# Hybrid attention and state-space block with gated merge and output projection

A Trainium2 kernel in Tile, and a series of changes to it. Each change is traced through the code, then its result is given.

The kernel streams its weights in units of 1024 columns, mostly through the ring tag `w`, splits weights and activations into high and low float32r parts, and multiplies them on TensorE into PSUM banks of the tags `g`, `m1` and `m2`. Wide products run in `gemm_pair`, which handles most row blocks directly and the blocks listed in `S_QUADS` with seven products, taking extra weight buffers from a `room` or from the ring. The state-space branch comes first, then `v`, sixteen attention heads, the `ga` gate, the attention projection `attend`, and the output projection with its final norm. Deferred work is queued by `after` and called at `tick()` or, for some calls, inside `gemm_a`, so it lands among the units of later products. Large buffers share the single-slot tags of pool `big`, such as `yo1a` and `xm`, and Tile orders accesses and hands each slot on when the earlier tile is done.

## The inputs

The reference program's inputs, by name, type and shape:

~~~text
x: float32 [1, 256, 2048]
norm_w: float32 [1, 2048]
w_in: float32 [1, 2048, 22592]
conv_w: float32 [1, 4, 6144]
conv_b: float32 [1, 6144]
dt_bias: float32 [1, 64]
a_log: float32 [1, 64]
d_skip: float32 [1, 64]
ssm_norm_w: float32 [1, 4096]
w_attn_branch: float32 [1, 2048, 2048]
w_ssm_branch: float32 [1, 4096, 2048]
w_out: float32 [1, 2048, 2048]
final_norm_w: float32 [2048]
~~~

## The kernel

This version passes the check below. Parts that the changes do not touch are left out, as marked.

~~~python
from contextlib import ExitStack, nullcontext
import numpy as np
import concourse.bass as bass
import concourse.tile as tile
from concourse import mybir
from concourse._compat import with_exitstack
F32 = mybir.dt.float32
F32R = mybir.dt.float32r
AF = mybir.ActivationFunctionType
ALU = mybir.AluOpType
PSUM = bass.MemoryType.PSUM
P = 128
S = 256
D = 2048
NH = 16
INNER = 4096
GROUPS = 8
SH = 64
EPS = 1e-6
KT = D // P
UNIT = 1024
UK = 8
UB = 2
SCALE = float(P) ** -0.5
L_AHEAD = 120
M_AHEAD = 200
T_LAGS = 1, 1
W_BUFS, H_BUFS = 5, 4
N_WARM = 4
X_CUTS = ((0, 1), (1, 2), (2, 4), (4, 6), (6, 8), (8, 10))
N_FINE = 4
N_ACT_X = 1
DT_LAG, CB_LAG, TURN_LAG, GT_LAG, Y_LAG, S_LAG, M_LAG = 2, 5, 3, 2, 11, 2, 2
Y_AFTER = 0, 0
GS_BEFORE = {0: (0, 1), 4: (2,)}
A_ORDERS = {0: (0, 1, 2, 4, 3, 6, 5, 7), 2: (0, 2, 1, 4, 3, 6, 5, 7)}
V_ORDERS = {0: (0, 1, 2, 4, 3, 5, 6, 7), 2: (0, 2, 1, 4, 3, 5, 6, 7)}
G_ORDERS = {c: (0, 2, 1, 4, 3, 5, 6, 7) for c in (0, 2)}
O_LEFT = {0: {0: (0, 3), 4: (1, 5)}, 2: {}}
O_ORDERS = {0: (0, 1, 2, 4, 3, 6, 5, 7), 2: None}
RX_UNITS = {c: 16 + c for c in range(1, 8)}
NEG = -1.0e30
S_QUADS = {
    ("ssm", 0): (5, 7, 8, 10, 11, 13), ("ssm", 2): (3, 5, 7, 8, 10, 11, 13),
    ("v", 0): (2, 4, 5, 6), ("v", 2): (2, 4, 5, 6), ("ga", 0): (2, 4, 5, 6), ("ga", 2): (2, 4, 5, 6),
    ("attn", 0): (2, 4, 6), ("attn", 2): (2, 4, 6), ("out", 0): (3, 5), ("out", 2): (3, 5),
}
SX_Y = S_QUADS[("ssm", 2)]
Y_SPARE = {q: int(q in S_QUADS[("ssm", 0)] and q in S_QUADS[("ssm", 2)]) for q in SX_Y}
SX_X = (2, 4, 5, 6)
O_BEHIND = 7, 14, 15, 17
SUMS_ATT = [(t, q) for t in [(n, c) for n in ("ga", "attn", "out") for c in (0, 2)] for q in S_QUADS[t]]
ATT_QUADS = sorted({*S_QUADS[("attn", 0)], *S_QUADS[("attn", 2)]})
SUMS_SSM = [(t, q) for t in (("ssm", 0), ("ssm", 2), ("v", 0), ("v", 2)) for q in S_QUADS[t]]
SUM_UNITS = 2, 9, 16
LEFT_EVERY, ATT_EVERY = 11, 4
SUM_LAG = 3
ROOM_SSM = 4
OFF_Q, OFF_K, OFF_V, OFF_ZA = 0, D, 2 * D, 3 * D
OFF_ZS = 4 * D
OFF_X = OFF_ZS + INNER
OFF_B = OFF_X + INNER
OFF_C = OFF_B + GROUPS * P
OFF_DT = OFF_C + GROUPS * P
OFF_GA = OFF_DT + SH
OFF_GS = OFF_GA + D
def weight_plan():
    plan = []
    def cols(tag, src, off, n_kt):
        plan.append((tag, "a", src, off, n_kt, P))
    def rows(tag, src, off, n_kt):
        plan.append((tag, "b", src, off, n_kt, 512))
    def pair(tag, src, off, n_kt):
        plan.append((tag, "p", src, off, n_kt, 1024))
    plan.append((("first", 0), "m", "w_in", (OFF_B, OFF_C, OFF_X, OFF_ZS), KT, 512))
    plan.append((("dt", 0), "a", "w_in", OFF_DT, KT, SH))
    for g in range(GROUPS):
# ... lines 78 to 96 left out
    for c in (0, 2):
        pair(("attn", c), "w_attn_branch", c * 512, KT)
    for c in (0, 2):
        pair(("out", c), "w_out", c * 512, KT)
    return plan
PLAN = weight_plan()
FIRST = {}
N_UNITS = 0
for _tag, _form, _src, _off, _nkt, _w in PLAN:
    FIRST[_tag] = N_UNITS
    N_UNITS += _nkt * _w // UNIT
def lay_weights(mats):
    out = np.empty((N_UNITS, P, UNIT), np.float32)
    for tag, form, src, off, n_kt, w in PLAN:
        if form == "m":
            m = np.concatenate([mats[src][:, o : o + P] for o in off], axis=1)
        else:
            m = mats[src][:, off : off + w]
        uk = UNIT // w
        n = n_kt // uk
        if form == "p":
            m = m.reshape(n // 2, 2, P, 2, 512)
            for q in range(n // 2):
# ... lines 120 to 123 left out
                else:
                    out[f : f + 2] = m[q].reshape(2, P, UNIT)
            continue
        out[FIRST[tag] : FIRST[tag] + n] = m.reshape(n, uk, P, w).transpose(0, 2, 1, 3).reshape(n, P, UNIT)
    return out
N_PK = 16 + 4 * 48 + 48 + 32 + 32 + 2
def lay_params(norm_w, conv_w, conv_b, ssm_norm_w, d_skip, dt_bias, a_log):
    pk = np.zeros((P, N_PK), np.float32)
    pk[:, 0:16] = norm_w.reshape(16, P).T
    pk[:, 16:208] = conv_w.reshape(4, 48, P).transpose(2, 0, 1).reshape(P, 192)
    pk[:, 208:256] = conv_b.reshape(48, P).T
    pk[:, 256:288] = ssm_norm_w.reshape(32, P).T
    pk[:64, 288:320] = d_skip.reshape(32, 2)[:, 0][None, :]
    pk[64:, 288:320] = d_skip.reshape(32, 2)[:, 1][None, :]
    pk[:SH, 320] = dt_bias
    pk[:SH, 321] = a_log
    return pk
N_CST = 384 * 3 + 128 * 3
# ... lines 142 to 161 left out
def hybrid_block(ctx: ExitStack, tc: tile.TileContext, wall, xt, x, pk_d, cst_d, fw_d, out):
# ... lines 163 to 165 left out
    lead = ctx.enter_context(tc.tile_pool(name="lead", bufs=1))
    big = ctx.enter_context(tc.tile_pool(name="big", bufs=1))
    stream = ctx.enter_context(tc.tile_pool(name="stream", bufs=4))
    cpool = ctx.enter_context(tc.tile_pool(name="const", bufs=1))
    dram = ctx.enter_context(tc.tile_pool(name="dram", bufs=1, space=bass.MemoryType.DRAM))
    ps = ctx.enter_context(tc.tile_pool(name="ps", bufs=1, space=PSUM))
    pk = lead.tile([P, N_PK], F32, name="pk", tag="pk")
    half = lead.tile([P, 2], F32, name="half", tag="half")
    a_neg = lead.tile([SH, 1], F32, name="a_neg", tag="a_neg")
    cw = lead.tile([P, 240], F32, name="cw", tag="cw")
    XT = big.tile([P, KT, 2 * S], F32R, name="XT", tag="xm")
    cst = cpool.tile([P, N_CST - 768], F32, name="cst", tag="cst")
# ... lines 178 to 183 left out
    def bank(tag, bufs, name):
        return ps.tile([P, 512], F32, name=name, tag=tag, bufs=bufs)
# ... lines 186 to 189 left out
    def behind_unit(n, f):
        on_unit.setdefault(n, []).append(f)
    def ring(name):
        return stream.tile([P, UNIT], F32, name=name, tag="w", bufs=W_BUFS)
    def spill(kept, key, name, src, shape):
        kept[key] = dram.tile([P, *shape], F32, name=name, tag=name)
        nc.sync.dma_start(kept[key], src)
    def sum_jobs(jobs, units, places):
        def get(tag, q, t, b11, behind):
            n = FIRST[tag] + 2 * q
            for dst, src in ((t, wall[n + 1]), (b11, wall[n, :, :512])):
                gp.tensor_copy(dst[:, 0:1], behind)
                nc.sync.dma_start(dst, src)
        def add(tag, q, t, b11, res, behind):
            gp.tensor_copy(res[:, 0:1], behind)
            ve.tensor_tensor(res[:, :512], t[:, :512], b11, ALU.subtract)
            ve.tensor_tensor(res[:, 512:], t[:, 512:], res[:, :512], ALU.subtract)
            spill(presum, (tag, q), f"t_{tag[0]}{tag[1]}_{q}", res, [UNIT])
        for n, ((tag, q), u) in enumerate(zip(jobs, units)):
            t, b11, res = places[n % len(places)]
            behind_unit(u, lambda behind, a=(tag, q, t, b11): get(*a, behind))
            behind_unit(u + SUM_LAG, lambda behind, a=(tag, q, t, b11, res): add(*a, behind))
    def load(n, cuts=(0, UNIT)):
        if n not in loaded:
            loaded[n] = stream.tile([P, UNIT], F32, name=f"w{n}", tag="w", bufs=W_BUFS)
        for a, b in zip(cuts, cuts[1:]):
            nc.sync.dma_start(loaded[n][:, a:b], wall[n, :, a:b])
    def unit(n, shape):
# ... lines 218 to 220 left out
        h = stream.tile([P, UNIT], F32R, name=f"h{n}", tag="h", bufs=H_BUFS)
        l = stream.tile([P, UNIT], F32R, name=f"l{n}", tag="l", bufs=H_BUFS)
        cuts = (0, UNIT // 2, UNIT) if n < N_FINE else (0, UNIT)
        with tc.high_priority(L_AHEAD) if n >= KT // UB else nullcontext():
            for a, b in zip(cuts, cuts[1:]):
# ... lines 226 to 231 left out
    def split(src, hi, lo, scale=1.0):
        ac.activation(hi, src, AF.Copy, scale=scale)
        if isinstance(scale, float):
            ve.tensor_tensor(lo, src, hi.bitcast(F32), ALU.subtract)
        else:
            ve.scalar_tensor_tensor(lo, src, scale, hi.bitcast(F32), ALU.mult, ALU.subtract)
    def blocks(t, c):
        return [t[:, i, (c + j) * 512 : (c + j + 1) * 512] for i in range(2) for j in range(2)]
    def kt_of(t, kt):
        return t[kt // 8][:, kt % 8, :] if isinstance(t, list) else t[:, kt, :]
    def two_kts(t, q):
        t, q = (t[q // 4], q % 4) if isinstance(t, list) else (t, q)
        return t[:, 2 * q : 2 * q + 2, :]
    now = [0]
    due = []
    def after(ticks, f, inside=0):
        due.append((now[0] + ticks + inside / 2, f))
    def run_due(until):
        while True:
            ready = [d for d in due if d[0] <= until]
            if not ready:
                break
            d = min(ready, key=lambda e: e[0])
            due.remove(d)
            d[1]()
    def tick(final=False):
        now[0] += 1
        run_due(float("inf") if final else now[0])
    def gemm_a(tag, xs_of, acc=None):
# ... lines 261 to 263 left out
        for u in range(KT // UK):
            h, l = unit(FIRST[tag] + u, (UK, P))
            for kk in range(UK):
                kt = u * UK + kk
                m = xs_of(kt)
                pe.matmul(acc, h[:, kk, :], m, start=(kt == 0), stop=False)
                if kt == 0:
                    run_due(now[0] + 0.5)
                pe.matmul(acc[:, S:], l[:, kk, :], m[:, :S], start=False, stop=(kt == KT - 1))
        return acc
    def gemm_dt(src):
# ... lines 275 to 281 left out
        for u, tag in enumerate("hl"):
            hl = stream.tile([P, UNIT], F32R, name=f"{tag}{n}", tag=tag, bufs=H_BUFS)
# ... lines 284 to 289 left out
            for kk in range(half_kt):
                kt = u * half_kt + kk
                pe.matmul(
                    acc, hl[:, kk].rearrange("p n m -> p (n m)"), kt_of(src, kt), start=(kt == 0), stop=(kt == KT - 1)
                )
        return acc
    def project(tag, acc=None):
        return gemm_a(tag, lambda kt: XT[:, kt, :], acc)
    def gemm_first(tag, prepare, load_on):
        name = f"{tag[0]}{tag[1]}"
        accs = [bank("g", 4, f"ps_{name}_{j}") for j in range(4)]
        for u in range(KT // UB):
# ... lines 302 to 307 left out
            for kk in range(UB):
                kt = u * UB + kk
                m = kt_of(yT, kt)
                for j, acc in enumerate(accs):
                    js = slice(j * P, (j + 1) * P)
                    pe.matmul(acc, h[:, kk, js], m, start=(kt == 0), stop=False)
                    pe.matmul(acc[:, S:], l[:, kk, js], m[:, :S], start=False, stop=(kt == KT - 1))
        return accs
    def evac(acc, out_ap, name, scale=1.0):
        lo = ev.tile([P, S], F32, name=f"lo_{name}", tag="lo", bufs=2)
        ac.activation(lo, acc[:, S:], AF.Copy, scale=scale)
        if scale == 1.0:
            ve.tensor_tensor(out_ap, acc[:, :S], lo, ALU.add)
        else:
            ve.scalar_tensor_tensor(out_ap, acc[:, :S], scale, lo, ALU.mult, ALU.add)
    def th_tile(name):
        if ev is ssm_pool[0]:
            return ev.tile([P, S], F32, name=f"th_{name}", tag="th", bufs=2)
        return lead.tile([P, S], F32, name=f"th_{name}", tag="pk")
    def half_silu(h, out_ap, name):
        th = th_tile(name)
        ac.activation(th, h, AF.Tanh)
        ve.scalar_tensor_tensor(out_ap, th, 1.0, h, ALU.add, ALU.mult)
    def gemm_b(tag, x_of, acc="g"):
        name = f"{tag[0]}{tag[1]}"
        accs = [bank(acc, 4 if acc == "g" else 2, f"ps_{name}_{i}") for i in range(2)]
        for u in range(KT // UB):
# ... lines 335 to 337 left out
            for kk in range(UB):
                kt = u * UB + kk
                x = x_of(kt)
                for i in range(2):
                    xh = x[:, i * P : (i + 1) * P]
                    xl = x[:, S + i * P : S + (i + 1) * P]
                    pe.matmul(accs[i], xh, h[:, kk], start=(kt == 0), stop=False)
                    pe.matmul(accs[i], xh, l[:, kk], start=False, stop=False)
                    pe.matmul(accs[i], xl, h[:, kk], start=False, stop=(kt == KT - 1))
        return accs
    def keep_left(key, x, spare, t):
        sx = t.bitcast(F32R).rearrange("p (e n s) -> p e n s", e=2, n=4)[:, :, spare:]
        turn_x(sx, t.rearrange("p (n m) -> p n m", n=2), x, spare)
        spill(lefts, key, f"sxd_{key[0]}{key[1]}", sx.bitcast(F32), [2, 4 - spare, P])
    def plain_unit(tag, q):
        return FIRST[tag] + 2 * max(n for n in range(q + 1) if n not in S_QUADS[tag])
    def new_sx(pool, bufs, spare, name):
        return pool.tile([P, 2, 4 - spare, P], F32R, name=f"sx_{name}", tag=f"sx{spare}", bufs=bufs)
    def fetch_left(kept, pool, bufs, key, x, spare, u):
        def get(behind):
            sx = new_sx(pool, bufs, spare, f"{key[0]}{key[1]}")
            gp.tensor_copy(sx[:, 0, 0, 0:1], behind)
            nc.sync.dma_start(sx.bitcast(F32), lefts[key])
            kept[key[1]] = left_parts(sx, x, spare)
        behind_unit(u, get)
    def left_parts(sx, x, spare):
        parts = [(sx[:, 0, n], sx[:, 1, n]) for n in range(4 - spare)]
        return [(x[:, 0, P:S], x[:, 0, S + P :])] + parts if spare else parts
# ... lines 366 to 380 left out
    def gemm_pair(tag, x_of, n_kt, sxs, swap, extra={}, close=1, order=None, room={}):
# ... lines 382 to 387 left out
        def banks(ts, s):
            return [bank(t, 4 if t == "g" else 2, f"{s}_{name}_{n}") for n, t in enumerate(ts)]
        def triple(acc, xh, xl, h, l, start, stop):
            pe.matmul(acc, xh, h, start=start, stop=False)
            pe.matmul(acc, xh, l, start=False, stop=False)
            pe.matmul(acc, xl, h, start=False, stop=stop)
        es = banks(e_tags, "ps")
        prods = []
        order = order or range(n_q)
        seven = [q for q in order if q in quads]
        for at, q in enumerate(order):
            tick()
# ... lines 400 to 404 left out
            if q not in quads:
# ... lines 406 to 412 left out
                for e, i, c in steps:
                    ae, k, h, l = e
                    triple(
                        es[2 * i + c], *ae[i][k], h[:, c], l[:, c],
                        start=(at == 0 and k == 0), stop=(at == n_q - 1 and e is ready[-1]),
                    )
                continue
            if not prods:
                prods = banks(p_tags, "pp")
            made = (tag, q) in presum
            def place(kind):
                if not room.get(kind):
                    t = ring(f"{kind}{n}")
                    return t[:, 512:] if kind == "wc" else t
                seats[kind] = seats.get(kind, -1) + 1
                return room[kind][seats[kind] % len(room[kind])]
            wa = ring(f"wa{n}")
            nc.sync.dma_start(wa, wall[n])
# ... lines 431 to 438 left out
            def hl(where, suffix, tags, bufs):
                return [
                    where.tile([P, UNIT], F32R, name=f"{t}{suffix}{n}", tag=t, bufs=bufs) for t in tags
                ]
            def part(src, h, l):
                ac.activation(h, src, AF.Copy)
                ve.tensor_tensor(l, src, h.bitcast(F32), ALU.subtract)
# ... lines 446 to 474 left out
        return es, prods
    def fold(prods, dst):
        d11, d12, d21, d22 = dst
        p1, p5, p6, p7 = prods
        ac.activation(d11, p1, AF.Copy)
        ac.activation(d22, p5, AF.Copy)
        ve.tensor_tensor(d12, p6, d11, ALU.add)
        ve.tensor_tensor(d21, p7, d12, ALU.add)
        ve.tensor_tensor(d12, d12, d22, ALU.add)
        ve.tensor_tensor(d22, d21, d22, ALU.add)
    def gates(tag, th, src, scales=(0.5, 0.5)):
        accs = gemm_b(tag, lambda kt: kt_of(src, kt))
        for i in range(2):
            ac.activation(th[:, i, tag[1] * 512 : tag[1] * 512 + 512], accs[i], AF.Tanh, scale=scales[i])
    def rsqrt_rows(sums, n, name):
        var = lead.tile([P, 2], F32, name=f"var_{name}", tag="var", bufs=1)
        ve.tensor_scalar(var, sums, 1.0 / n, EPS, ALU.mult, ALU.add)
        r = lead.tile([P, 2], F32, name=f"r_{name}", tag="rr", bufs=1)
        gp.tensor_tensor(r, var, half, ALU.pow)
        hr = lead.tile([P, 2], F32, name=f"hr_{name}", tag="hr", bufs=1)
        ve.tensor_scalar(hr, r, 0.5, None, ALU.mult)
        return r, hr
    def spread(r, name):
        diag = ev.tile([P, S], F32, name=f"diag_{name}", tag="eh", bufs=2)
        rb = bank("m2", 2, f"rb_{name}")
        for i in range(2):
            ve.tensor_scalar(diag[:, i * P : (i + 1) * P], ident, r[:, i : i + 1], None, ALU.mult)
            pe.matmul(rb[:, i * P : (i + 1) * P], ones, diag[:, i * P : (i + 1) * P], start=True, stop=True)
        return rb
    xr = big.tile([P, KT, S], F32, name="xr", tag="yo1a")
    early = big.tile([P, 13, S], F32, name="early", tag="yo1b")
    dts, rx = early[:SH, :12, :], early[:, 12, :]
    def half_kts(name, tag):
        return big.tile([P, KT // 2, 2 * S], F32R, name=name, tag=tag)
    yT = [half_kts(f"yT{n}", f"yo0{n}") for n in "ab"]
    ssq = cpool.tile([P, 2, S], F32, name="ssq", tag="ssq")
# ... lines 511 to 514 left out
    th_s = big.tile([P, 2, D], F32, name="th_s", tag="sgs")
    nc.sync.dma_start(pk[:, :KT], pk_d[:, :KT])
    for n, (a, b) in enumerate(X_CUTS):
        (nc.scalar if n < N_ACT_X else nc.sync).dma_start(xr[:, a:b, :], xt[:, a:b, :])
        if n < 2:
            load(0, (n * UNIT // 2, (n + 1) * UNIT // 2))
        elif n < 5:
            load(n - 1)
    ac.activation(a_neg, half[:SH, 0:1], AF.Exp)
    def split_x(kt):
        split(xr[:, kt], kt_of(yT, kt)[:, :S], kt_of(yT, kt)[:, S:], scale=pk[:, kt : kt + 1])
    def fetch(dst, src, behind):
        gp.tensor_copy(dst[:, 0:1], behind)
        nc.sync.dma_start(dst, src)
    def load_behind(n, behind):
        loaded[n] = ring(f"w{n}")
        fetch(loaded[n], wall[n], behind)
    behind_unit(0, lambda behind: load_behind(4, behind))
    def load_on(u):
        if u:
            load(u + 4)
        if u < 3:
            nc.sync.dma_start(xr[:, 2 * u + 10 : 2 * u + 12, :], xt[:, 2 * u + 10 : 2 * u + 12, :])
        if u == 3:
            nc.sync.dma_start(pk[:, KT:], pk_d[:, KT:])
    def x_block(n):
        return th_s[:, n // 2, n % 2 * D // 2 : (n % 2 + 1) * D // 2]
    def fetch_x(n, behind):
        fetch(x_block(n), x[n // 2 * P : (n // 2 + 1) * P, n % 2 * D // 2 : (n % 2 + 1) * D // 2], behind)
# ... lines 544 to 548 left out
    def later_rx(n):
        def copy(behind):
            rx_of[n] = rxs[:, n]
            gp.tensor_copy(rx_of[n][:, 0:1], behind)
            gp.tensor_copy(rx_of[n], rx)
        return copy
    def norm_x(c):
        cs = slice(2 * c, 2 * c + 2)
        r = rx_of.get(c, rx)
        ve.tensor_tensor(xr[:, cs], xr[:, cs], r.unsqueeze(1).to_broadcast([P, 2, S]), ALU.mult)
        for kt in range(2 * c, 2 * c + 2):
            split(xr[:, kt], XT[:, kt, :S], XT[:, kt, S:], scale=pk[:, kt : kt + 1])
    acum_d = dram.tile([SH, S], F32, name="acum_d", tag="acum_d")
    with tc.tile_pool(name="ssm", bufs=2) as sp:
        ev = sp
        ssm_pool.append(sp)
        for tag in ("lo", "eh", "th"):
            sp.tile([P, S], F32, name=f"first_{tag}", tag=tag, bufs=2)
        rxs = sp.tile([P, 12, S], F32, name="rxs", tag="gt", bufs=1)
        dtT = sp.tile([P, 2, SH], F32, name="dtT", tag="dtT", bufs=1)
        acT = sp.tile([P, 2, SH], F32, name="acT", tag="acT", bufs=1)
        crT = sp.tile([P, SH], F32, name="crT", tag="crT", bufs=1)
        part = sp.tile([P, 4], F32, name="part", tag="part", bufs=1)
        sums = sp.tile([P, 2], F32, name="sums", tag="sums", bufs=1)
        sp.tile([P, 16], F32, name="line_s", tag="line", bufs=1)
        def dt_sum(acc):
            hx, lx = dts[:, 6, :], dts[:, 7, :]
            ac.activation(hx, acc[:SH, S:], AF.Copy)
            ac.activation(lx, acc[SH:, :S], AF.Copy)
            ve.tensor_tensor(hx, acc[:SH, :S], hx, ALU.add)
            ve.tensor_tensor(hx, hx, lx, ALU.add)
        def dt_chain():
            used = []
            def tmp():
                used.append(0)
                return dts[:, len(used) - 1, :]
# ... lines 585 to 607 left out
            nc.sync.dma_start(acum_d, ac_t)
            after(DT_LAG, lambda: dt_turn(dt, ac_t))
        def dt_turn(dt, ac_t):
            tp = bank("m1", 2, "dt_tp")
            for i, src in enumerate((dt, ac_t)):
                for c in range(2):
                    o = (2 * i + c) * SH
                    pe.transpose(tp[:, o : o + SH], src[:, c * P : (c + 1) * P], ident[:SH, :SH])
            ve.tensor_copy(dtT, tp[:, 0:128].rearrange("p (c h) -> p c h", c=2))
            ve.tensor_copy(acT, tp[:, 128:256].rearrange("p (c h) -> p c h", c=2))
            lastb = bank("m2", 2, "lastb")
            pe.matmul(lastb[:, :SH], sel, acT[:, 0], start=True, stop=True)
            ve.tensor_tensor(crT, lastb[:, :SH], acT[:, 0], ALU.subtract)
        def collect(acc, name):
            raw = sp.tile([P, 260], F32, name=f"raw_{name}", tag="raw", bufs=3)
            gp.memset(raw[:, 0:4], 0.0)
            evac(acc, raw[:, 4:], name)
            return raw
        def conv(raw, ct, out_ap, name, late=False):
            if late:
                ve.tensor_tensor(raw[:, 4:], raw[:, 4:], rx_of[7], ALU.mult)
            h = ev.tile([P, S], F32, name=f"cv_{name}", tag="eh", bufs=2)
            ac.activation(h, raw[:, 4:], AF.Identity, scale=cw[:, 144 + ct : 145 + ct], bias=cw[:, 192 + ct : 193 + ct])
            for k in range(3):
                ve.scalar_tensor_tensor(
                    h, raw[:, 1 + k : 1 + k + S], cw[:, 48 * k + ct : 48 * k + ct + 1], h, ALU.mult, ALU.add
                )
            half_silu(h, out_ap, name)
        def make_cb(g, bt, ct_, cb):
            p = bank("m1", 2, f"cbp{g}")
            pe.matmul(p[:, :S], bt[:, :P], ct_, start=True, stop=True)
            pe.matmul(p[:, S : S + P], bt[:, P:], ct_[:, P:], start=True, stop=True)
            ve.tensor_tensor(cb, p[:, :384], mask3, ALU.mult)
        def decays(g, i, cb, state):
            if i == 0:
                state["gt"] = sp.tile([P, 8, 384], F32, name=f"gt{g}", tag="gt", bufs=1)
            t = 4 * g + i
            acb = sp.tile([P, 2, S], F32, name=f"acb{t}", tag="acb", bufs=1)
# ... lines 646 to 660 left out
        def turn(g, state):
            state["xdt"] = sp.tile([P, 2, 2, 4, 64], F32, name=f"xdt{g}", tag="xdt", bufs=1)
# ... lines 663 to 677 left out
        def scan(g, state):
# ... lines 679 to 691 left out
            for v, yp in enumerate(yps):
                after(Y_AFTER[v], lambda a=(2 * g + v, yp, state["xs"][v], state["zs"][v]): gather(*a))
        def gather(u, yp, xs, zs):
            if True:
                y1 = sp.tile([P, 2, S], F32, name=f"y1_{u}", tag="y1", bufs=1)
# ... lines 697 to 704 left out
                if u in (8, 12):
                    yT.append(half_kts(f"yT1{u}", "yo1a" if u == 8 else "yo1b"))
                for i in range(2):
                    t = 2 * u + i
                    split(y1[:, i], kt_of(yT, t)[:, :S], kt_of(yT, t)[:, S:], scale=nw[:, t : t + 1])
        def new_group(g):
            return (
                sp.tile([P, S], F32, name=f"bt{g}", tag="bt", bufs=1),
                sp.tile([P, S], F32, name=f"ct{g}", tag="ct", bufs=1),
                sp.tile([P, 384], F32, name=f"cb{g}", tag="cb", bufs=2),
            )
        def new_pair(u, name):
            return sp.tile([P, 2, S], F32, name=f"{name}{u}", tag=name, bufs=4)
# ... lines 718 to 725 left out
        def find_r():
            for n in range(4):
                ac.activation(x_block(n), x_block(n), AF.Square, accum_out=part[:, n : n + 1])
            ve.tensor_tensor(sums, part[:, 0:4:2], part[:, 1:4:2], ALU.add)
            r, hr = rsqrt_rows(sums, D, "x")
            hr_x.extend(hr[:, i : i + 1] for i in range(2))
            ve.tensor_copy(rx, spread(r, "x")[:, :S])
            ve.tensor_scalar(cw, pk[:, 16:256], 0.5, None, ALU.mult)
        def finish_z0():
            ve.tensor_tensor(zh0, zh0, rx_of[7], ALU.mult)
            half_silu(zh0, zh0, "z0")
        after(2, find_r)
        after(3, lambda: norm_x(0))
        for c, u in RX_UNITS.items():
            behind_unit(u, lambda behind, c=c: (later_rx(c)(behind), norm_x(c)))
# ... lines 741 to 746 left out
        ):
            after(ticks, f)
        after(12, lambda: make_cb(0, *group), 1)
        for c in GS_BEFORE[0]:
            gates(("gs", c), th_s, yT, hr_x)
        sums_at = big.tile([P, 4, UNIT], F32, name="sums_at", tag="yo1b")
# ... lines 753 to 758 left out
        def left_x(q, behind):
            gp.tensor_copy(at[:, 0:1], behind)
            keep_left(("x", q), two_kts(XT, q), 0, at)
        for n, q in enumerate(SX_X):
            behind_unit(begin + 3 + n * LEFT_EVERY, lambda behind, q=q: left_x(q, behind))
        for g in range(GROUPS):
            if g:
                for c in GS_BEFORE.get(g, ()):
                    gates(("gs", c), th_s, XT)
                group = new_group(g)
                conv(collect(project(("B", g)), f"B{g}"), 32 + g, group[0], f"B{g}")
                conv(collect(project(("C", g)), f"C{g}"), 40 + g, group[1], f"C{g}")
                after(CB_LAG, lambda a=(g, *group): make_cb(*a), 1)
            cb = group[2]
            state = {"xs": [first["xs"]], "zs": [first["zs"]]} if g == 0 else {"xs": [], "zs": []}
            for t in range(max(4 * g, 1), 4 * g + 4):
# ... lines 775 to 778 left out
                if t % 4 == 3:
                    gate = 4 * len(GS_BEFORE.get(g + 1, ()))
                    after(TURN_LAG + gate * 3 // 4, lambda a=(g, state): turn(*a))
                    y_lag = Y_LAG + gate
                    for k in range(4):
                        after(GT_LAG + k if k < 3 else y_lag - 2, lambda a=(g, k, cb, state): decays(*a))
                    after(y_lag, lambda a=(g, state): scan(*a), 1)
                    for q in (2 * g, 2 * g + 1):
                        if q in SX_Y:
                            after(
                                y_lag + 2 + Y_AFTER[1] + q % 2 * 3,
                                lambda q=q, g=g: keep_left(
# ... lines 791 to 797 left out
                zh = ev.tile([P, S], F32, name=f"zh{t}", tag="eh", bufs=2)
                evac(acc, zh, f"z{t}", scale=0.5)
                half_silu(zh, state["zs"][-1][:, i], f"z{t}")
        gates(("gs", 3), th_s, XT)
        tick(final=True)
    mul = ctx.enter_context(tc.tile_pool(name="mul", bufs=1))
    def scale_gate():
        tot = bank("m1", 2, "tot_y")
        for i in range(2):
            for n in range(2):
                pe.matmul(
                    tot[:, 2 * i : 2 * i + 2], ssq[:, n, i * P : (i + 1) * P], ones[:, 0:2],
                    start=(n == 0), stop=(n == 1),
                )
        _, hr = rsqrt_rows(tot[:, 0:4:2], INNER, "y")
        for i in range(2):
            ac.activation(th_s[:, i], th_s[:, i], AF.Identity, scale=hr[:, i : i + 1], bias=hr[:, i : i + 1])
    xk = ctx.enter_context(tc.tile_pool(name="xk", bufs=1))
    sx_of_x = {}
    for n, q in enumerate(SX_X[:1]):
        fetch_left(sx_of_x, xk, 1, ("x", q), two_kts(XT, q), 0, FIRST[("ssm", 2)] + 24 + 4 * n)
    def room_of(t, n_wt, n_wc):
        t = t.rearrange("p (n m) -> p n m", m=512)
        return {
            "wt": [t[:, 2 * n : 2 * n + 2].rearrange("p n m -> p (n m)") for n in range(n_wt)],
            "wc": [t[:, 2 * n_wt + n] for n in range(n_wc)],
        }
    with tc.tile_pool(name="xp", bufs=1) as xp:
        sxs = {}
        ssm_room = room_of(xp.tile([P, ROOM_SSM * 512], F32, name="room_s", tag="room"), 0, ROOM_SSM)
        for q in SX_Y:
            fetch_left(sxs, xp, sum(s == Y_SPARE[q] for s in Y_SPARE.values()), ("y", q), two_kts(yT, q), Y_SPARE[q], plain_unit(("ssm", 0), q - 3 if q in S_QUADS[("ssm", 0)] else 12))
        for c in (0, 2):
            es, prods = gemm_pair(
                ("ssm", c), lambda kt: kt_of(yT, kt), 2 * KT, sxs, c == 2, {} if c else {2: [scale_gate]},
                room=ssm_room,
            )
            tmp = [mul.tile([P, UNIT], F32, name=f"tmp_{t}{c}", tag=t, bufs=2) for t in ("ht", "lt")]
            dst = [t[:, n * 512 : n * 512 + 512] for t in tmp for n in range(2)]
            fold(prods, dst)
            for d, e, g in zip(dst, es, blocks(th_s, c)):
                ve.tensor_tensor(d, e, d, ALU.add)
                ve.tensor_tensor(g, g, d, ALU.mult)
    def open_gate(c, es, prods):
        dst = blocks(th_a, c)
        fold(prods, dst)
        for d, e in zip(dst, es):
            ve.tensor_tensor(d, e, d, ALU.add)
            ac.activation(d, d, AF.Tanh, scale=0.5)
    vt = big.tile([P, 2, D], F32, name="vt", tag="yo1a")
    th_a = big.tile([P, 2, D], F32, name="th_a", tag="yo1b")
    xl = ctx.enter_context(tc.tile_pool(name="xl", bufs=1))
    dc = xl.tile([P, 768], F32, name="dc", tag="dc")
    dist_c, count_c = dc[:, :384], dc[:, 384:]
    behind_unit(FIRST[("v", 2)] + 1, lambda behind: fetch(dc, cst_d[:, :768], behind))
    room = room_of(big.tile([P, 6 * 512], F32, name="room_v", tag="yo0a"), 2, 2)
    if True:
        for n, q in enumerate(SX_X[1:]):
            fetch_left(sx_of_x, xl, len(SX_X) - 1, ("x", q), two_kts(XT, q), 0, FIRST[("v", 0)] + 1 + n)
        for c in (0, 2):
            es, prods = gemm_pair(
                ("v", c), lambda kt: XT[:, kt, :], KT, sx_of_x, c == 2, order=V_ORDERS[c], room=room
            )
            dst = blocks(vt, c)
            fold(prods, dst)
            for d, e in zip(dst, es):
                ve.tensor_tensor(d, e, d, ALU.add)
    sx_of_o = {}
    with tc.tile_pool(name="att", bufs=2) as ap:
        ev = ap
        oaT = [half_kts("oaTa", "yo0a")]
        def scores(h, q, k, p):
            sps = bank("m1", 2, f"sps{h}")
            pe.matmul(sps[:, :P], q[:, :P], k[:, :P], start=True, stop=True)
            pe.matmul(sps[:, P:384], q[:, P:], k, start=True, stop=True)
            t = cpool.tile([P, 384], F32, name=f"t{h}", tag="ssq")
            slope = 2.0 ** (-8.0 * (h + 1) / NH)
            ve.scalar_tensor_tensor(t, dist_c, slope / SCALE, sps[:, :384], ALU.mult, ALU.add)
            st = ap.tile([P, 8], F32, name=f"st{h}", tag="st", bufs=1)
            parts = ((0, P), (P, 384))
            for i, (a, b) in enumerate(parts):
# ... lines 879 to 890 left out
        def turn_p(h, p, pT):
            tps = bank("m1", 2, f"ptp{h}")
            for i in range(3):
                pe.transpose(tps[:, i * P : (i + 1) * P], p[:, i * P : (i + 1) * P], ident)
            ac.activation(pT, tps[:, :384], AF.Copy)
        def mix(h, pT, za):
            ops = bank("m2", 2, f"ops{h}")
            o = za
            hs = slice(h * P, (h + 1) * P)
            pe.matmul(ops[:, :S], vt[:, 0, hs], pT[:, :S], start=True, stop=False)
            pe.matmul(ops[:, P:S], vt[:, 1, hs], pT[:, S:384], start=False, stop=True)
            ve.tensor_tensor(o, ops[:, :S], za, ALU.mult)
            if h == 8:
                oaT.append(half_kts("oaTb", "yo0b"))
            split(o, kt_of(oaT, h)[:, :S], kt_of(oaT, h)[:, S:])
            q = h // 2
            if h % 2 == 1 and q in ATT_QUADS:
                keep_left(("o", q), two_kts(oaT, q), 0, mul.tile([P, UNIT], F32, name=f"sxt_o{q}", tag="ht", bufs=2))
        sum_jobs(
            SUMS_ATT, range(FIRST[("q", 0)] + 7, N_UNITS, ATT_EVERY),
            [
                (th_a[:, i, :UNIT], th_a[:, 1, UNIT + 512 * i : UNIT + 512 * i + 512], th_a[:, 0, UNIT:])
                for i in range(2)
            ],
        )
        for h in range(NH):
            q, k = (ap.tile([P, S], F32, name=f"{n}T{h}", tag=f"{n}T", bufs=2) for n in "qk")
            for n, d in (("q", q), ("k", k)):
                evac(project((n, h)), d, f"{n}{h}")
            p = ap.tile([P, 384], F32, name=f"p{h}", tag="p", bufs=2)
            pT = ap.tile([P, 384], F32, name=f"pT{h}", tag="pT", bufs=1)
            za = ap.tile([P, S], F32, name=f"za{h}", tag="za", bufs=3)
            after(S_LAG + (6, 4, 2)[max(h - 13, 0)], lambda a=(h, pT, za): mix(*a))
            after(S_LAG + (3 if h < 15 else 1), lambda a=(h, p, pT): turn_p(*a))
            after(S_LAG + (h == 0), lambda a=(h, q, k, p): scores(*a))
            zh = ev.tile([P, S], F32, name=f"zah{h}", tag="eh", bufs=2)
            evac(project(("za", h)), zh, f"za{h}", scale=0.5)
            half_silu(zh, za, f"za{h}")
        for n, q in enumerate(ATT_QUADS):
            fetch_left(
                sx_of_o, xl if n else xk, max(1, n and len(SX_X) - 1), ("o", q), two_kts(oaT, q), 0, FIRST[("ga", 2)] + O_BEHIND[n]
            )
        room = {"wt": [th_a[:, i, UNIT:] for i in range(2)]}
        for c in (0, 2):
            if c:
                fin = big.tile([P, 2, D], F32, name="fin", tag="yo1a")
                room = {"wt": [fin[:, i, UNIT:] for i in range(2)], "wc": [fin[:, i, :512] for i in range(2)]}
            es, prods = gemm_pair(
                ("ga", c), lambda kt: XT[:, kt, :], KT, sx_of_x, c == 2, order=G_ORDERS[c], room=room
            )
            open_gate(c, es, prods)
        tick(final=True)
    with tc.tile_pool(name="fin", bufs=2) as fp:
        def turn_m(c, pair, b):
            tp = bank(b, 4 if b == "g" else 2, f"mtp{c}{pair}")
            for kk in range(2):
                for i in range(2):
                    o = c * 512 + (2 * pair + kk) * P
                    pe.transpose(tp[:, kk * S + i * P : kk * S + (i + 1) * P], th_s[:, i, o : o + P], ident)
            ks = slice(4 * c + 2 * pair, 4 * c + 2 * pair + 2)
            split(tp.rearrange("p (k s) -> p k s", k=2), mT[:, ks, :S], mT[:, ks, S:])
        def merge(c, i, acc):
            cs = slice(c * 512, (c + 1) * 512)
            ta, ts = th_a[:, i, cs], th_s[:, i, cs]
            ve.scalar_tensor_tensor(ta, ta, 1.0, acc, ALU.add, ALU.mult)
            ve.scalar_tensor_tensor(ts, ta, 0.5, ts, ALU.mult, ALU.add)
        def attend(c):
            es, prods = gemm_pair(
                ("attn", c), lambda kt: kt_of(oaT, kt), KT, sx_of_o, c == 2, order=A_ORDERS[c], room=room
            )
            dst = blocks(fin, c)
            with tc.high_priority(M_AHEAD) if c else nullcontext():
                fold(prods, dst)
                for n in (0, 2, 1, 3):
                    ve.tensor_tensor(dst[n], es[n], dst[n], ALU.add)
                    merge(c + n % 2, n // 2, dst[n])
        attend(0)
        mT = big.tile([P, KT, 2 * S], F32R, name="mT", tag="xm")
        for n in range(4):
            after(T_LAGS[n // 2], lambda a=(n // 2, n % 2, "g"): turn_m(*a))
        attend(2)
        for n in range(4):
            after(M_LAG + 1 + n // 2, lambda a=(2 + n // 2, n % 2, ("m1", "m2")[n % 2]): turn_m(*a))
        for n in range(4):
            i, cs = n // 2, slice(n % 2 * UNIT, (n % 2 + 1) * UNIT)
            behind_unit(
                FIRST[("out", 0)] + (1, 3, 5, 8)[n],
                lambda behind, i=i, cs=cs: fetch(fin[:, i, cs], x[i * P : (i + 1) * P, cs], behind),
            )
        fw = big.tile([P, D], F32, name="fw", tag="yo0b")
        behind_unit(FIRST[("out", 0)] + 12, lambda behind: fetch(fw, fw_d.partition_broadcast(P), behind))
        fs = fp.tile([P, 2, 64], F32, name="fs", tag="fs", bufs=1)
        spare = big.tile([P, 8, 512], F32, name="spare", tag="yo0a")
        out_room = room_of(big.tile([P, 6 * 512], F32, name="room_o", tag="yo1b"), 2, 2)
        sxs = {}
        def left_m(n, q):
            both = int(q in S_QUADS[("out", 0)])
            sxs[q] = turn_x(new_sx(fp, 1 + both, both, f"m{q}"), spare[:, 4 + 2 * n : 6 + 2 * n], two_kts(mT, q), both)
        for c0 in (0, 2):
            es, prods = gemm_pair(
                ("out", c0), lambda kt: mT[:, kt, :], KT, sxs, c0 == 2,
                {q: [lambda a=a: left_m(*a)] for q, a in O_LEFT[c0].items()},
                2 if c0 else 1, O_ORDERS[c0], out_room,
            )
            fold(prods, [spare[:, n] for n in range(4)])
            for i in range(2):
                fc = fin[:, i, c0 * 512 : c0 * 512 + 1024]
                ve.tensor_tensor(fc, fc, spare[:, 2 * i : 2 * i + 2].rearrange("p n m -> p (n m)"), ALU.add)
            for i in range(2):
                f = fs[:, i, :8]
                for c, acc in zip((c0, c0 + 1), es[2 * i : 2 * i + 2]):
                    cs = slice(c * 512, (c + 1) * 512)
                    y = fp.tile([P, 512], F32, name=f"y{c}{i}", tag="y", bufs=2)
                    ve.tensor_tensor(y, fin[:, i, cs], acc, ALU.add)
                    ac.activation(acc, y, AF.Square, scale=float(D) ** -0.5, accum_out=f[:, c : c + 1])
                    ve.tensor_tensor(fin[:, i, cs], y, fw[:, cs], ALU.mult)
                    if c == 2:
                        gp.tensor_tensor(f[:, 4:5], f[:, 0:1], f[:, 1:2], ALU.add)
# ... lines 1009 to 1013 left out
        for i in range(2):
            r = fs[:, i, 7:8]
            for c in range(4):
                cs = slice(c * 512, (c + 1) * 512)
                if c == 0 or (c == 3 and i == 0):
                    ac.activation(fin[:, i, cs], fin[:, i, cs], AF.Copy, scale=r)
                else:
                    ve.tensor_scalar(fin[:, i, cs], fin[:, i, cs], r, None, ALU.mult)
                queue = nc.scalar if c % 2 == 0 else nc.sync
                queue.dma_start(out[i * P : (i + 1) * P, cs], fin[:, i, cs])
def kernel(x, norm_w, w_in, conv_w, conv_b, dt_bias, a_log, d_skip, ssm_norm_w,
           w_attn_branch, w_ssm_branch, w_out, final_norm_w):
# ... lines 1026 to 1044 left out
    args = [
        nc.dram_tensor(f"in_{n}", a.shape, mybir.dt.from_np(a.dtype), kind="ExternalInput").ap()
        for n, a in arrays.items()
    ]
    out = nc.dram_tensor("out_0", (S, D), F32, kind="ExternalOutput").ap()
# ... lines 1050 to 1054 left out
~~~

## The check

Each version is built for the chip and then run in the instruction-level simulator with its race detector on. The run must end, and the outputs must be finite and agree with the reference within bounds. A version can fail by a data race (a PSUM bank conflict among them), a semaphore race, a deadlock, NaN or inf, wrong values, a read of memory that it has not written, or a refusal by the build. The simulator fills memory that was never written with NaN and refuses most reads of bytes that still belong to an earlier tile. Tile gives a tile its slot at its first write; tiles of one tag take their slots in the order in which the code first writes them, while other ready work may be reordered; a deadlock over slots is found when the kernel is built.

## Change 1, to the kernel above

~~~diff
--- before.py
+++ after.py
@@ -56,6 +56,7 @@
 LEFT_EVERY, ATT_EVERY = 11, 4
 SUM_LAG = 3
 ROOM_SSM = 4
+GA_TICKS = 9
 OFF_Q, OFF_K, OFF_V, OFF_ZA = 0, D, 2 * D, 3 * D
 OFF_ZS = 4 * D
 OFF_X = OFF_ZS + INNER
@@ -930,17 +931,20 @@
             fetch_left(
                 sx_of_o, xl if n else xk, max(1, n and len(SX_X) - 1), ("o", q), two_kts(oaT, q), 0, FIRST[("ga", 2)] + O_BEHIND[n]
             )
-        room = {"wt": [th_a[:, i, UNIT:] for i in range(2)]}
+        room = {}
+        def room_g():
+            room.update(room_of(big.tile([P, 6 * 512], F32, name="room_g", tag="yo1a"), 2, 2))
+        after(GA_TICKS, room_g)
         for c in (0, 2):
-            if c:
-                fin = big.tile([P, 2, D], F32, name="fin", tag="yo1a")
-                room = {"wt": [fin[:, i, UNIT:] for i in range(2)], "wc": [fin[:, i, :512] for i in range(2)]}
             es, prods = gemm_pair(
                 ("ga", c), lambda kt: XT[:, kt, :], KT, sx_of_x, c == 2, order=G_ORDERS[c], room=room
             )
             open_gate(c, es, prods)
         tick(final=True)
     with tc.tile_pool(name="fin", bufs=2) as fp:
+        fin = big.tile([P, 2, D], F32, name="fin", tag="yo1a")
+        mT = big.tile([P, KT, 2 * S], F32R, name="mT", tag="xm")
+        room = room_of(mT[:, 10:].rearrange("p n m -> p (n m)").bitcast(F32), 2, 2)
         def turn_m(c, pair, b):
             tp = bank(b, 4 if b == "g" else 2, f"mtp{c}{pair}")
             for kk in range(2):
@@ -956,7 +960,7 @@
             ve.scalar_tensor_tensor(ts, ta, 0.5, ts, ALU.mult, ALU.add)
         def attend(c):
             es, prods = gemm_pair(
-                ("attn", c), lambda kt: kt_of(oaT, kt), KT, sx_of_o, c == 2, order=A_ORDERS[c], room=room
+                ("attn", c), lambda kt: kt_of(oaT, kt), KT, sx_of_o, c == 2, order=A_ORDERS[c]
             )
             dst = blocks(fin, c)
             with tc.high_priority(M_AHEAD) if c else nullcontext():
@@ -965,7 +969,6 @@
                     ve.tensor_tensor(dst[n], es[n], dst[n], ALU.add)
                     merge(c + n % 2, n // 2, dst[n])
         attend(0)
-        mT = big.tile([P, KT, 2 * S], F32R, name="mT", tag="xm")
         for n in range(4):
             after(T_LAGS[n // 2], lambda a=(n // 2, n % 2, "g"): turn_m(*a))
         attend(2)
~~~

The change fills the `ga` room from a tile `room_g` on tag `yo1a` after `GA_TICKS` ticks, makes `fin` and `mT` before `attend`, and gives `attend` no room. Two things are to be checked: whether the last `mix` reads `vt` before `room_g` is first written, and whether the `W_BUFS` slots of tag `w` suffice wherever `place` now falls back to `ring`.

`mix` of head 15 is queued with `S_LAG` + 2 = 4 ticks, before `after(GA_TICKS, room_g)` is called. A `ga` pass has eight ticks, one for each entry of `G_ORDERS[c]`, so nine ticks means the first tick of the second pass. During the whole first pass `room` is empty and nothing there needs `room_g`. Its banks, both of `m2` included, come free after `open_gate`, so `mix` gets its `ops` bank and reads `vt`. Then `yo1a` passes to `room_g`, whose first seat is asked for by quad 2, second in the second pass. `fin` follows on that slot, first written by `fold` in `attend(0)`.

`place` falls back to `ring` for quads 2, 4, 5 and 6 of the first `ga` pass and for 2, 4 and 6 of `attend`. One quad claims at most `wa`, `wt` and `wc`, three of `W_BUFS` = 5 slots. Each is freed when its contents have been turned into high and low parts, and those feed matmuls into banks that the pass can claim in code order. No reader waits for a later quad's ring tile, so the oldest claims always drain.

Verdict: it passes the check.

Result: the version passed the check.

## Change 2, to the kernel above

~~~diff
--- before.py
+++ after.py
@@ -855,9 +855,7 @@
         for n, q in enumerate(SX_X[1:]):
             fetch_left(sx_of_x, xl, len(SX_X) - 1, ("x", q), two_kts(XT, q), 0, FIRST[("v", 0)] + 1 + n)
         for c in (0, 2):
-            es, prods = gemm_pair(
-                ("v", c), lambda kt: XT[:, kt, :], KT, sx_of_x, c == 2, order=V_ORDERS[c], room=room
-            )
+            es, prods = gemm_pair(("v", c), lambda kt: XT[:, kt, :], KT, sx_of_x, c == 2, order=V_ORDERS[c])
             dst = blocks(vt, c)
             fold(prods, dst)
             for d, e in zip(dst, es):
~~~

The change drops `room=room` from the two `v` calls of `gemm_pair`, so `place` takes their `wt` and `wc` buffers from `ring`. Two things are to be checked: whether the `W_BUFS` slots of tag `w` can be freed in the order in which the `v` passes claim them, and whether the unwritten tile `room_v` leaves tag `yo0a` free for `oaTa`.

`S_QUADS` lists quads 2, 4, 5 and 6 for both `v` passes. With no room, each claims at most `wa`, `wt` and `wc` from `ring`, three of `W_BUFS` = 5 slots, in code order. A claim is freed when its contents have been turned into high and low parts, and these feed matmuls into the pass's own `es` and `prods`. `tick(final=True)` emptied `due` before the `ssm` passes, so no deferred call competes for banks, and the `ssm` banks are released by their `fold` and the adds that follow. Quads 5 and 6, and in the first pass 2 and 4 too, stand next to each other, and such a pair claims up to six tiles, but the sixth only waits for a tile of the earlier quad, whose readers need nothing from the later one. The claims drain in order.

`room_v` is made on `yo0a`, and now no line writes it. A tile gets its slot at its first write, so it claims none. The slot goes from the first of the four tiles of `yT`, last read in the `ssm` passes, to `oaTa`, first written by `split` in `mix` of head 0. `room` is rebound before `ga`, so nothing reads the unwritten tile.

Verdict: it passes the check.

Result: the version passed the check.

## Change 3, to the kernel above

~~~diff
--- before.py
+++ after.py
@@ -930,17 +930,17 @@
             fetch_left(
                 sx_of_o, xl if n else xk, max(1, n and len(SX_X) - 1), ("o", q), two_kts(oaT, q), 0, FIRST[("ga", 2)] + O_BEHIND[n]
             )
-        room = {"wt": [th_a[:, i, UNIT:] for i in range(2)]}
+        room = room_of(big.tile([P, 6 * 512], F32, name="room_g", tag="yo1a"), 2, 2)
         for c in (0, 2):
-            if c:
-                fin = big.tile([P, 2, D], F32, name="fin", tag="yo1a")
-                room = {"wt": [fin[:, i, UNIT:] for i in range(2)], "wc": [fin[:, i, :512] for i in range(2)]}
             es, prods = gemm_pair(
                 ("ga", c), lambda kt: XT[:, kt, :], KT, sx_of_x, c == 2, order=G_ORDERS[c], room=room
             )
             open_gate(c, es, prods)
         tick(final=True)
     with tc.tile_pool(name="fin", bufs=2) as fp:
+        fin = big.tile([P, 2, D], F32, name="fin", tag="yo1a")
+        mT = big.tile([P, KT, 2 * S], F32R, name="mT", tag="xm")
+        room = room_of(mT[:, 10:].rearrange("p n m -> p (n m)").bitcast(F32), 2, 2)
         def turn_m(c, pair, b):
             tp = bank(b, 4 if b == "g" else 2, f"mtp{c}{pair}")
             for kk in range(2):
~~~

The change gives both `ga` passes a room in a new tile `room_g` on `yo1a`, and makes `fin` and an `mT` whose tail is the room of `attend`. Two things are to be checked: whether the last `mix` reads `vt` before `room_g` is first written, and whether `attend(2)` is done with that `mT` before `turn_m` first writes the one made after `attend(0)`.

`room_g` serves the first `ga` pass from its first seven-product quad, quad 2, which is second in `G_ORDERS[0]`. `mix` of head 15 is due 4 ticks after it is queued, with one projection, `za`, in between, so it is called in the pass's third tick, behind quad 2. It still has to read `vt`, which holds the only slot of `yo1a`.

`mix` needs a bank of `m2` for `ops`. The pass's four `es` and four `prods` take all of `g`, `m1` and `m2`, are claimed earlier in the code, the `prods` by quad 2 itself, and are freed by `open_gate` after the last quad. Tiles of a tag are first written in code order, so `ops` cannot go ahead. Quad 2's seat waits for `vt`, `vt` for `mix`, `mix` for `m2`, and `m2` for quad 2: a deadlock.

The other place is a second fault. `turn_m` first writes the later `mT` in the first tick of `attend(2)`, whose quads 2, 4 and 6 still use the earlier one on the single `xm` slot. `ga` is stuck first, since it must finish with `XT` before either `mT` can take `xm`.

Verdict: it deadlocks.

Result: the version deadlocked.

~~~text
DeadlockException: Deadlock detected!
Tile mT_12216 (needed by I-12300, InstDMACopy from kernel.py::434) is waiting for a slot of tag 'xm' of pool 'big' (bufs=1); all of that tag's slots are held by XT_76.
Tile room_g_11479 (needed by I-11575, InstDMACopy from kernel.py::434) is waiting for a slot of tag 'yo1a' of pool 'big' (bufs=1); all of that tag's slots are held by vt_7772.
Tile room_o_12913 (needed by I-13125, InstDMACopy from kernel.py::434) is waiting for a slot of tag 'yo1b' of pool 'big' (bufs=1); all of that tag's slots are held by th_a_7773.
Tile w392_11704 (needed by I-11705, InstDMACopy from kernel.py::216) is waiting for a slot of tag 'w' of pool 'stream' (bufs=5); all of that tag's slots are held by w387_11620, w388_11626, w391_11698, wa389_11572, wa393_11656.
[cut]
~~~

## Change 4, on top of change 1

~~~diff
--- before.py
+++ after.py
@@ -959,16 +959,15 @@
             ve.scalar_tensor_tensor(ta, ta, 1.0, acc, ALU.add, ALU.mult)
             ve.scalar_tensor_tensor(ts, ta, 0.5, ts, ALU.mult, ALU.add)
         def attend(c):
-            es, prods = gemm_pair(
-                ("attn", c), lambda kt: kt_of(oaT, kt), KT, sx_of_o, c == 2, order=A_ORDERS[c]
-            )
-            dst = blocks(fin, c)
+            es, prods = gemm_pair(("attn", c), lambda kt: kt_of(oaT, kt), KT, sx_of_o, c == 2, order=A_ORDERS[c])
+            dst = blocks(vt, c)
             with tc.high_priority(M_AHEAD) if c else nullcontext():
                 fold(prods, dst)
                 for n in (0, 2, 1, 3):
                     ve.tensor_tensor(dst[n], es[n], dst[n], ALU.add)
                     merge(c + n % 2, n // 2, dst[n])
         attend(0)
+        mT = big.tile([P, KT, 2 * S], F32R, name="mT", tag="xm")
         for n in range(4):
             after(T_LAGS[n // 2], lambda a=(n // 2, n % 2, "g"): turn_m(*a))
         attend(2)
~~~

The change makes `attend` fold its products into `vt` instead of `fin`, and makes a second `mT` on tag `xm` after `attend(0)`. Two things are to be checked: whether `vt` still owns the `yo1a` slot when `attend` writes it, given the writes to `room_g` in `ga`, and whether `turn_m` and the `out` passes use one `mT` that can take the `xm` slot.

`room_g` sits on `yo1a`, one slot, and is filled into `room` at tick 9, the first tick of the second `ga` pass. Quad 2, second in `G_ORDERS[2]`, then takes its seats there. `vt` has the slot since the `v` passes, and with `dst = blocks(vt, c)` its last access is no longer `mix` but `merge` in `attend(2)`.

The seat of quad 2 waits for `vt` to be released. That release waits for `merge`, which reads `ta` from `th_a` blocks that `open_gate(2, ...)` must write first. `open_gate` needs the second pass's `es` and `prods` complete, quad 2 included. So `room_g` waits for `vt`, and `vt` waits for a pass that cannot go on without `room_g`.

The first `mT` is written by nothing, since `attend` passes no `room`, so it claims no slot. `turn_m` and the `out` lambda look `mT` up when called and both find the second one, which can follow `XT` on `xm`. That place holds, but the build finds the deadlock on `yo1a`.

Verdict: it deadlocks.

Result: the version deadlocked.

~~~text
DeadlockException: Deadlock detected!
Tile room_g_11879 (needed by I-11923, InstDMACopy from kernel.py::435) is waiting for a slot of tag 'yo1a' of pool 'big' (bufs=1); all of that tag's slots are held by vt_7772.
Tile room_o_12933 (needed by I-13145, InstDMACopy from kernel.py::435) is waiting for a slot of tag 'yo1b' of pool 'big' (bufs=1); all of that tag's slots are held by th_a_7773.
Tile w408_12046 (needed by I-12047, InstDMACopy from kernel.py::217) is waiting for a slot of tag 'w' of pool 'stream' (bufs=5); all of that tag's slots are held by w403_11962, w404_11968, w407_12040, wa405_11920, wa409_11998.
If the tiles on a line above must be live at the same time, raise bufs= for their tag or give some of them another tag.
  line 1052, in kernel: with tile.TileContext(nc, schedule_with_timeline_sim=True) as tc:
~~~
